# A change to a kernel

A Trainium2 kernel in Tile. Each change is traced through the code before it is run; then its result is given, and at the end why.

## The inputs

From the reference program:

~~~python
D_MODEL = 2048
BATCH = 1
SEQ = 512
DEPTH = 2
N_A_LAYERS = DEPTH // 2
N_B_LAYERS = DEPTH - N_A_LAYERS
SSM_WIDTH = D_MODEL // 2
SSM_GROUP = 16
SSM_GROUPS = SSM_WIDTH // SSM_GROUP
SSM_STATE = 64
DT_MIN = 0.001
DT_MAX = 0.1
N_HEADS = 16
HEAD_DIM = 128
N_KV_HEADS = 4
HEADS_PER_KV = N_HEADS // N_KV_HEADS
ATTN_WIDTH = N_HEADS * HEAD_DIM
KV_WIDTH = N_KV_HEADS * HEAD_DIM
N_BRANCH = 3
CMP_BLOCK = 32
CMP_STRIDE = 16
SEL_BLOCK = 64
N_SELECT = 16
WINDOW = 512
Q_BLOCK = 64
B_IN_WIDTH = ATTN_WIDTH * (1 + N_BRANCH) + N_BRANCH * N_HEADS
LN_EPS = 1e-5
DEEPNORM_ALPHA = (2 * DEPTH) ** 0.25
DEEPNORM_BETA = (8 * DEPTH) ** -0.25
MASK_VALUE = -1e30
FORCE_SCORE = 1e6
kernel_name = "yoco_s5_nsa_deepnorm_trunk"
~~~

The reference program's inputs, by name, type and shape:

~~~text
x: float32 [1, 512, 2048]
a_w_in: float32 [1, 2048, 2048]
a_lam_re: float32 [1, 64, 64]
a_lam_im: float32 [1, 64, 64]
a_log_dt: float32 [1, 64]
a_b_re: float32 [1, 64, 64, 16]
a_b_im: float32 [1, 64, 64, 16]
a_c_re: float32 [1, 64, 16, 64]
a_c_im: float32 [1, 64, 16, 64]
a_d: float32 [1, 1024]
a_w_glu: float32 [1, 1024, 1024]
a_b_glu: float32 [1, 1024]
a_w_out: float32 [1, 1024, 2048]
kv_w: float32 [2048, 3072]
cmp_pos_k: float32 [32, 128]
cmp_w1_k: float32 [4096, 128]
cmp_w2_k: float32 [128, 128]
cmp_pos_v: float32 [32, 128]
cmp_w1_v: float32 [4096, 128]
cmp_w2_v: float32 [128, 128]
b_w_in: float32 [1, 2048, 8240]
b_w_out: float32 [1, 2048, 2048]
ln_g: float32 [2, 2048]
ln_b: float32 [2, 2048]
~~~

## The kernel

This version passes the check below. Parts that the changes do not touch are left out, as marked.

~~~python
import math
from collections import deque
from contextlib import ExitStack
import numpy as np
import concourse.bass as bass
import concourse.tile as tile
from concourse import mybir
from concourse.masks import make_identity
F32 = mybir.dt.float32
F32R = mybir.dt.float32r
I32 = mybir.dt.int32
AF = mybir.ActivationFunctionType
OP = mybir.AluOpType
AX = mybir.AxisListType
PSUM = bass.MemoryType.PSUM
DRAM = bass.MemoryType.DRAM
T = 512
D = 2048
KD = D // 128
E = 1024
KE = E // 128
G = 64
GP = 8
L = 8
NCH = T // L
NH = 16
NKV = 4
ALPHA = 4.0 ** 0.25
LN_EPS = 1e-5
NEG = -1e30
MAGIC = 12582912.0
class Weights:
    RAW, HL = 3, 3
    def __init__(self, nc, pool, units):
        self.nc, self.pool, self.units = nc, pool, units
        self.extra, self.side, self.whole = {}, {}, set()
        self.pool_units = set()
        self.raw, self.hl = {}, {}
        self.nd = self.ns = 0
    def _dma(self):
        i = self.nd
        ap = self.units[i]
        t = self.pool.tile([128, 1024], F32, tag="wr", name="wr", bufs=self.RAW)
        n = ap.shape[1]
        self.nc.sync.dma_start(t[:, :n], ap)
        self.raw[i] = t
        self.nd += 1
    def _split(self):
# ... lines 49 to 51 left out
        if i in self.side:
            pool, k = self.side[i]
            t = pool.tile([128, k, 2 * (n // k)], F32R, name="wside")
# ... lines 55 to 61 left out
        pool, tag, bufs = self.extra.get(i, (self.pool, "", self.HL))
        hl = pool.tile([128, 2, 1024], F32R, tag="hl" + tag, name="hl", bufs=bufs)
# ... lines 64 to 69 left out
    def ahead(self, i, loads=RAW - 1):
        i = min(i, len(self.units) - 1)
        while self.ns <= i:
            while self.nd <= min(self.ns + loads, len(self.units) - 1):
                self._dma()
            self._split()
        while self.nd <= min(self.ns + loads, len(self.units) - 1):
            self._dma()
    def get(self, i, ahead=2, loads=RAW - 1):
        self.ahead(i + ahead, loads)
        return self.hl.pop(i)
class Background:
    def __init__(self, lanes, in_turn=False):
        self.order = (lambda i: i) if in_turn else (lambda i: self.ready[i])
        self.lanes = [deque() for _ in range(lanes)]
        self.ready = [0] * lanes
        self.now = 0
    def add(self, lane, gen):
        self.lanes[lane].append(gen)
# ... lines 89 to 102 left out
    def step(self):
        for lane in sorted(range(len(self.lanes)), key=self.order):
            if self.advance(lane):
                return True
        return False
    def tick(self, n=3, most=1):
        self.now += n
        for lane in sorted(range(len(self.lanes)), key=self.order):
            if self.ready[lane] <= self.now and self.advance(lane):
                most -= 1
                if not most:
                    return
    def drain(self):
        while self.step():
            pass
        assert not any(self.lanes)
GAP = 18
REST = 21
GS = (12, 24, 24, 24, 24, 21, 24)
GC = (18, 18, 18)
GV = (24, 24, 24, 24, 24, 24)
LANES = (0, 2, 3, 1)
TICK = (3, 1)
def emit(tc, A, out):
    nc = tc.nc
    V, S, P, PE, SP = nc.vector, nc.scalar, nc.gpsimd, nc.tensor, nc.sync
    units, index = [], {}
    def add_units(name, ap, lo=0):
        for i in range(ap.shape[0]):
            index[name, i] = len(units)
            units.append(ap[i])
    units += [A["w_in_a"][0][:, :512], A["w_in_a"][0][:, 512:]] + [A["w_in_a"][i] for i in range(1, 8)]
    for what in L0_TILES:
# ... lines 136 to 142 left out
    for what in seq:
# ... lines 144 to 155 left out
    with ExitStack() as top:
        const = top.enter_context(tc.tile_pool(name="const", reuse_waits="tile", bufs=1))
        wp = top.enter_context(tc.tile_pool(name="wp", reuse_waits="tile", bufs=1))
        xp = top.enter_context(tc.tile_pool(name="xp", reuse_waits="tile", bufs=1))
        dram = top.enter_context(tc.tile_pool(name="dram", bufs=1, space=DRAM))
        W = Weights(nc, wp, units)
        c = Core(tc, A, W, index, const, xp)
        c.scope, c.dram = top, dram
        sz_d = dram.tile([KE, 128, T], F32, name="sz_d")
        x1_d = dram.tile([4, 128, D], F32, name="x1_d")
        y_d = dram.tile([NH, 128, T], F32, name="y_d")
# ... lines 167 to 173 left out
        with ExitStack() as sc:
            y.pool = sc.enter_context(tc.tile_pool(name="yr", reuse_waits="tile", bufs=5, side="right"))
            project_out(c, sc, index["b_w_out"], OUT1, NH, y.h, y.l, y.prep, x1_d, A["ln_g"][1], A["ln_b"][1], out, False)
class Core:
    def __init__(self, tc, A, W, index, const, xp):
        self.tc, self.nc, self.A, self.W, self.index, self.xp = tc, tc.nc, A, W, index, xp
        self.ident = const.tile([128, 128], F32, name="ident")
        make_identity(self.nc, self.ident)
    def mm3(self, o, sh, sl, mh, ml, start, stop):
        PE = self.nc.tensor
        PE.matmul(o, sh, mh, start=start, stop=False)
        PE.matmul(o, sh, ml, start=False, stop=False)
        PE.matmul(o, sl, mh, start=False, stop=stop)
    def split(self, src, h, l):
        self.nc.scalar.copy(h, src)
        self.nc.vector.tensor_tensor(l, src, h.bitcast(F32), OP.subtract)
def horner(V, out, x, c):
    V.tensor_scalar(out, x, c[-1], None, OP.mult)
    for k in range(len(c) - 2, -1, -1):
        V.scalar_tensor_tensor(out, out, c[k], x, OP.add, OP.mult)
# ... lines 194 to 244 left out
def paced(gen, gap):
    for _ in gen:
        yield gap
PAD = 16 * (L - 1)
class S5:
    def __init__(self, c, sc, gT, bg):
        tc = c.tc
        self.bg, self.U = bg, {}
        self.u_d = c.dram.tile([8, GP, 16, L, NCH], F32, name="u_d")
        self.y_d = c.dram.tile([8, L, 16, GP, NCH], F32, name="ys_d")
        self.c, self.tc, self.nc, self.A, self.ident, self.gT = c, tc, tc.nc, c.A, c.ident, gT
        self.p1 = sc.enter_context(tc.tile_pool(name="s5p", reuse_waits="tile", bufs=1, side="right"))
        self.tb = sc.enter_context(tc.tile_pool(name="s5t", reuse_waits="tile", bufs=1, side="right"))
        self.ps = sc.enter_context(tc.tile_pool(name="s5ps", reuse_waits="tile", bufs=1, space=PSUM, side="right"))
        self.tab, self.raw, self.rot = {}, {}, {}
        self.summed = self.done = -1
        self.AC = None
        self.banks = False
        self.k_d = c.dram.tile([8, GP, 16, PAD + 128], F32, name="k_d")
        zero = self.tb.tile([64, PAD], F32, tag="ta", name="zero")
        self.nc.gpsimd.memset(zero, 0.0)
        self.nc.gpsimd.dma_start(self.k_d[:, :, :, :PAD].rearrange("t g c n -> (t g) c n"),
                                 zero.unsqueeze(1).to_broadcast([64, 16, PAD]))
    def load(self, ct):
        if ct >= 8 or ct in self.raw:
            return
        raw = self.tb.tile([128, 4, GP, 16], F32, tag="raw", name="raw", bufs=2)
        self.nc.gpsimd.dma_start(raw, self.A["bc"][ct])
        dk = self.tb.tile([16, GP, 16], F32, tag="dk", name="dk", bufs=2)
        self.nc.gpsimd.dma_start(dk, self.A["d"][ct].partition_broadcast(16))
        self.raw[ct] = raw, dk
    def params(self):
        nc, A, p1 = self.nc, self.A, self.p1
        V, S, P, SP = nc.vector, nc.scalar, nc.gpsimd, nc.sync
        scratch = self.tb.tile([128, 18, G], F32, tag="ta", name="scratch")
        pw = self.tb.tile([128, 17 * G], F32, tag="tb", name="pw")
        slot = iter(range(18))
        def new(nm):
            return scratch[:, next(slot)]
        lr, li, ld = new("lr"), new("li"), new("ld")
        for h in range(2):
# ... lines 286 to 288 left out
        sg = p1.tile([128, 1], F32, name="sg")
        V.memset(sg[0:64], 1.0)
        V.memset(sg[64:128], -1.0)
        self.sg = sg
# ... lines 293 to 306 left out
        X = pw[:, 512:].rearrange("p (g n) -> p g n", n=9)
        Y = p1.tile([128, G, 9], F32, name="Y")
        Xs = p1.tile([128, G, 9], F32, name="Xs")
# ... lines 310 to 322 left out
        cr = p1.tile([128, G], F32, name="cr")
        sci = p1.tile([128, G], F32, name="sci")
# ... lines 325 to 335 left out
        for lo, n in ((1, 1), (1, 2), (1, 4)):
# ... lines 337 to 340 left out
            if n > 1:
                xm, ym = xm.to_broadcast(shp), ym.to_broadcast(shp)
            t1 = pw[:, 0:256].rearrange("p (g n) -> p g n", n=4)[:, :, :n]
            t2 = pw[:, 256:512].rearrange("p (g n) -> p g n", n=4)[:, :, :n]
            dst = slice(m + 1, m + 1 + n)
            V.tensor_tensor(t1, xa, xm, OP.mult)
            V.tensor_tensor(t2, ya, ym, OP.mult)
            V.tensor_tensor(X[:, :, dst], t1, t2, OP.subtract)
            V.tensor_tensor(t1, xa, ym, OP.mult)
            V.tensor_tensor(t2, ya, xm, OP.mult)
            V.tensor_tensor(Y[:, :, dst], t1, t2, OP.add)
            yield
        V.tensor_scalar(Xs, X, sg, None, OP.mult)
        self.Y, self.Xs = Y, Xs
        yield
        m8 = p1.tile([128, G], F32, name="m8")
# ... lines 357 to 361 left out
    def turns(self, cs, sn, c, u0, u1, u2, u3, d, e):
        P, p1 = self.nc.gpsimd, self.p1
        AC = p1.tile([128, 6, G], F32, name="AC")
        AS = p1.tile([128, 6, G], F32, name="AS")
        c0, s0 = cs, sn
        for j in range(1, 9):
            dc, ds_ = (AC[:, j - 3], AS[:, j - 3]) if j >= 3 else ((u0, u1) if j == 1 else (u2, u3))
            P.tensor_tensor(c, c0, s0, OP.subtract)
            P.tensor_tensor(d, c0, s0, OP.add)
            P.tensor_tensor(e, c0, s0, OP.mult)
            P.tensor_tensor(dc, c, d, OP.mult)
            P.tensor_scalar(ds_, e, 2.0, None, OP.mult)
            c0, s0 = dc, ds_
            yield TPACE
            if j < 3:
                continue
            P.tensor_tensor(c, dc, dc, OP.mult)
            P.tensor_tensor(d, ds_, ds_, OP.mult)
            P.tensor_tensor(c, c, d, OP.add)
            P.tensor_scalar(c, c, -0.5, 1.5, OP.mult, OP.add)
            P.tensor_tensor(dc, dc, c, OP.mult)
            P.tensor_tensor(ds_, ds_, c, OP.mult)
            yield TPACE
        P.tensor_scalar(AS, AS, self.sg, None, OP.mult)
        self.AC, self.AS = AC, AS
        yield 1
    def rotation(self, ct):
        P, tb = self.nc.gpsimd, self.tb
        gs = slice(ct * GP, ct * GP + GP)
        C, Sn = (tb.tile([128, GP, NCH], F32, tag=n, name=n, bufs=2) for n in ("C", "Sn"))
        t1 = tb.tile([128, GP, 32], F32, tag="rt1", name="rt1")
        t2 = tb.tile([128, GP, 32], F32, tag="rt2", name="rt2")
        P.memset(C[:, :, 0:1], 1.0)
        P.memset(Sn[:, :, 0:1], 0.0)
        for m in range(6):
            n = 1 << m
            ac = self.AC[:, m, gs].unsqueeze(2)
            as_ = self.AS[:, m, gs].unsqueeze(2)
            if n == 1:
                P.tensor_copy(C[:, :, 1:2], ac)
                P.tensor_copy(Sn[:, :, 1:2], as_)
                continue
            ac, as_ = ac.to_broadcast([128, GP, n]), as_.to_broadcast([128, GP, n])
            a, b = t1[:, :, :n], t2[:, :, :n]
            P.tensor_tensor(a, C[:, :, :n], ac, OP.mult)
            P.tensor_tensor(b, Sn[:, :, :n], as_, OP.mult)
            P.tensor_tensor(C[:, :, n:2 * n], a, b, OP.subtract)
            P.tensor_tensor(a, C[:, :, :n], as_, OP.mult)
            P.tensor_tensor(b, Sn[:, :, :n], ac, OP.mult)
            P.tensor_tensor(Sn[:, :, n:2 * n], a, b, OP.add)
        self.rot[ct] = C, Sn
    def tables(self, ct):
        nc, tb = self.nc, self.tb
        V, S, P, PE, SP = nc.vector, nc.scalar, nc.gpsimd, nc.tensor, nc.sync
        gs = slice(ct * GP, ct * GP + GP)
        t = {}
        def new(nm, shape, bufs=1, tag=None):
            t[nm] = tb.tile([128] + shape, F32, tag=tag or nm, name=nm, bufs=bufs)
            return t[nm]
        self.load(ct)
        raw, dk = self.raw.pop(ct)
        R1, R2, D1, D2 = (raw[:, i] for i in range(4))
        sh = [128, GP, 16]
        cr = self.cr[:, gs].unsqueeze(2).to_broadcast(sh)
        sci = self.sci[:, gs].unsqueeze(2).to_broadcast(sh)
        B1, B2 = new("B1", [GP, 16]), new("B2", [GP, 16])
        ta, tb_ = new("ta", [GP, 9, 16]), new("tb", [GP, 9, 16])
        u, v = ta[:, :, 0], tb_[:, :, 0]
        V.tensor_tensor(u, R1, cr, OP.mult)
# ... lines 431 to 438 left out
        kd = tb.tile([16, GP, 16], F32, tag="kd", name="kd")
# ... lines 440 to 442 left out
        W1 = new("W1", [GP, 9, 16], 2)
        V.tensor_tensor(ta, self.Xs[:, gs].unsqueeze(3).to_broadcast(s9), D1.unsqueeze(2).to_broadcast(s9), OP.mult)
        yield
        V.tensor_tensor(tb_, self.Y[:, gs].unsqueeze(3).to_broadcast(s9), D2.unsqueeze(2).to_broadcast(s9), OP.mult)
        self.load(ct + 1)
        yield
        V.tensor_tensor(W1, ta, tb_, OP.subtract)
        yield
        Q, qb = (z[:, :, 0:8].rearrange("p g k c -> p g (k c)").rearrange("p g (c s) -> p g c s", s=L)
                 for z in (ta, tb_))
        s8 = [128, GP, 16, 8]
        V.tensor_tensor(Q, self.Xs[:, gs, 0:8].unsqueeze(2).to_broadcast(s8), B1s.unsqueeze(3).to_broadcast(s8), OP.mult)
        yield
        V.tensor_tensor(qb, self.Y[:, gs, 0:8].unsqueeze(2).to_broadcast(s8), B2s.unsqueeze(3).to_broadcast(s8), OP.mult)
        yield
        kp = tb.tile([16, GP, L, 16], F32, tag="kp", name="kp")
        kps = self.ps.tile([16, GP * 128], F32, tag="y", name="kps")
        for g in range(GP):
            PE.matmul(kps[:, g * 128:g * 128 + 128], B1[:, g], W1[:, g, 0:8], start=True, stop=True)
        S.copy(kp, kps.rearrange("p (g j c) -> p g j c", g=GP, j=L))
        yield
        V.tensor_tensor(Q, Q, qb, OP.subtract)
        yield
        V.tensor_tensor(kp[:, :, 0], kp[:, :, 0], kd, OP.add)
# ... lines 467 to 470 left out
        for g in range(GP):
            band = self.k_d[ct, g, 0, 0:128].unsqueeze(0)
            SP.dma_start(Tz[:, g].rearrange("p t c -> p (t c)"),
                         bass.AP(band.tensor, band.offset, [[n, 16], [16, L], [1, 128]]))
        Bst = new("Bst", [GP, 128])
        for half in range(2):
            qps = self.ps.tile([128, 4, 128], F32, tag="tp", name="qps", bufs=2)
# ... lines 478 to 482 left out
    def bring(self, ct):
        SP = self.nc.sync
        yield 12
        while self.summed < ct - 2:
            yield False
        U = self.tb.tile([128, GP, NCH], F32, tag="U", name="U", bufs=2)
        SP.dma_start(U, self.u_d[ct].rearrange("g c s k -> (c s) g k"))
        self.U[ct] = U
        yield 2
    def land(self, ct):
        yield 12
        self.nc.sync.dma_start(self.gT[:, ct].rearrange("p (s k) -> p s k", s=L),
                                self.y_d[ct].rearrange("s c g k -> (c g) s k"))
        yield 12
        self.done = ct
        yield 2
    def apply(self, ct):
        nc, tb = self.nc, self.tb
        V, S, P, PE, SP = nc.vector, nc.scalar, nc.gpsimd, nc.tensor, nc.sync
        U, t = self.U.pop(ct), self.tab.pop(ct)
        C, Sn = self.rot.pop(ct)
        def swap(z, by):
            zs = tb.tile([128, GP, NCH], F32, tag="sw", name="sw")
            by.dma_start(zs[0:64], z[64:128])
            by.dma_start(zs[64:128], z[0:64])
            return zs
        s1 = self.ps.tile([128, GP, NCH], F32, tag="s1", name="s1", bufs=2)
        for g in range(GP):
            PE.matmul(s1[:, g], t["Bst"][:, g], U[:, g], start=True, stop=True)
        e1 = tb.tile([128, GP, NCH], F32, tag="e1", name="e1")
        e2 = tb.tile([128, GP, NCH], F32, tag="e2", name="e2")
        H = tb.tile([128, GP, NCH], F32, tag="H", name="H")
        S.copy(e2, s1)
        s2 = swap(e2, S)
        V.tensor_tensor(e1, s1, C, OP.mult)
        M8 = tb.tile([128, GP, NCH], F32, tag="M8", name="M8")
        V.memset(M8[:, :, 0:1], 0.0)
        S.copy(M8[:, :, 1:], self.m8[:, ct * GP:ct * GP + GP].unsqueeze(2).to_broadcast([128, GP, NCH - 1]))
        yield
        V.tensor_tensor(e2, s2, Sn, OP.mult)
        V.tensor_tensor(e1, e1, e2, OP.add)
        def fl(z):
            return z.rearrange("p g k -> p (g k)")
        V.tensor_tensor_scan(fl(H), fl(M8), fl(e1), 0.0, OP.mult, OP.add)
        Hs = swap(H, SP)
        n = NCH - 1
        V.memset(e1[:, :, 0:1], 0.0)
        V.tensor_tensor(e1[:, :, 1:], H[:, :, :n], C[:, :, :n], OP.mult)
        yield
        V.tensor_tensor(e2[:, :, 1:], Hs[:, :, :n], Sn[:, :, :n], OP.mult)
        V.tensor_tensor(e1[:, :, 1:], e1[:, :, 1:], e2[:, :, 1:], OP.subtract)
        yield
        ys = self.ps.tile([128, GP, NCH], F32, tag="s1", name="yps", bufs=2)
        for g in range(GP):
            PE.matmul(ys[:, g], t["Tz"][:, g].rearrange("p t c -> p (t c)"), U[:, g], start=True, stop=False)
            PE.matmul(ys[:, g], t["W1"][:, g, 1:9].rearrange("p t c -> p (t c)"), e1[:, g], start=False, stop=True)
        self.summed = ct
        gy = tb.tile([128, GP, NCH], F32, tag="gy", name="gy")
        S.activation(gy, ys, AF.Gelu_apprx_tanh)
        S.dma_start(self.y_d[ct].rearrange("s c g k -> (s c) g k"), gy)
        self.bg.add(2, self.land(ct))
        yield
    def chain(self):
        yield from paced(self.params(), PACE)
        t, p = self.tables(0), self.tables(1)
        n = 0
        for what in START:
            if what == "r":
                while self.AC is None:
                    yield False
                self.rotation(len(self.rot))
            elif what == "t":
                while n == 6 and not self.banks:
                    yield False
                next(t)
                n += 1
            elif what == "p":
                next(p)
            yield SLOT
        for ct in range(8):
            while ct not in self.U:
                yield False
            a = self.apply(ct)
            t = p
            p = self.tables(ct + 2) if ct < 6 else iter(())
            for what in CYCLE:
                if what == "r" and ct < 6:
                    self.rotation(ct + 2)
                elif what in "atp":
                    next({"a": a, "t": t, "p": p}[what], None)
                yield SLOT
XL_DVE = (0, 1, 10, 11, 12, 13, 14, 15)
TPACE = 4
PACE = 10
EARLY = 2
ESPLIT = -4
UA = 1
SLOT = 3
START = 'tttttr.t.tttpp.tpr.p'
CYCLE = 'att.ttarattp.p.pp.a'
L0_TILES = [('u', 4), ('z', 0), ('u', 5), ('z', 1), ('u', 6), ('z', 2), ('z', 3), ('u', 7), ('z', 4), ('z', 5), ('z', 6), ('z', 7)]
def layer0_in(c, sc, sz_d):
    tc, nc, A, W, index, mm3, split = c.tc, c.nc, c.A, c.W, c.index, c.mm3, c.split
    V, S, P, PE, SP = nc.vector, nc.scalar, nc.gpsimd, nc.tensor, nc.sync
    xh = c.xp.tile([128, KD, T], F32R, tag="xh", name="xh")
    xl = c.xp.tile([128, KD, T], F32R, tag="xl", name="xl")
    left = ExitStack()
    g_p = left.enter_context(tc.tile_pool(name="gp", reuse_waits="tile", bufs=1))
    gT = g_p.tile([128, KE, T], F32, name="gT")
    pj = left.enter_context(tc.tile_pool(name="pj", reuse_waits="tile", bufs=2, space=PSUM))
    right = ExitStack()
    st = right.enter_context(tc.tile_pool(name="st", reuse_waits="tile", bufs=1, side="right"))
    bg = Background(3)
    s5 = S5(c, right, gT, bg)
    def z_out(n, ps):
        z = st.tile([128, T], F32, tag="z", name="z", bufs=2)
        S.activation(z, ps, AF.Tanh, scale=0.5)
        V.scalar_tensor_tensor(z, z, 1.0, ps, OP.add, OP.mult)
        SP.dma_start(sz_d[n], z)
    def u_out(n, ps):
        S.copy(gT[:, n].rearrange("p (s k) -> p s k", s=L), ps.rearrange("p (k s) -> p s k", s=L)[:, ::-1])
    def u_back(n):
        S.dma_start(s5.u_d[n].rearrange("g c s k -> (g c) (s k)"), gT[:, n])
        bg.add(1, s5.bring(n))
    def by_time(a):
        return a.rearrange("p (s k) -> p k s", s=L)
    def split_g(k):
        split(by_time(gT[:, k]), *(z.rearrange("p (k s) -> p k s", s=L) for z in gs[k]))
    spare = ("xr", "U", "U", "e1", "e2", "H")
    xr = {}
    def load_x(k):
        if k < KD:
            i = k % len(spare)
            pool = st if i == 0 else s5.tb
            xr[k] = pool.tile([128, T], F32, tag=spare[i], name="xr", bufs=spare.count(spare[i]))
            SP.dma_start(xr[k], A["xT"][k])
    bg.add(0, s5.chain())
    pss = [pj.tile([128, T], F32, tag="ps", name="ps") for _ in range(2)]
    pss += [s5.ps.tile([128, T], F32, tag="tp", name="ps", bufs=2) for _ in range(2)]
# ... lines 622 to 625 left out
    for u, ks in enumerate([(0,), (1,)] + [(k, k + 1) for k in range(2, KD, 2)]):
        h, l = W.get(u, 0, 1)
        for k in ks:
            load_x(k + 3)
            x = xr.pop(k)
            S.copy(xh[:, k], x)
            (V if k in XL_DVE else P).tensor_tensor(xl[:, k], x, xh[:, k].bitcast(F32), OP.subtract)
            if k == ks[-1]:
                W.ahead(u + 1)
# ... lines 635 to 645 left out
    s5.banks = True
    gs = [tuple(g_p.tile([128, T], F32R, tag=f"g{k}{z}", name="g") for z in "hl") for k in range(EARLY)]
    for what in L0_TILES:
# ... lines 649 to 651 left out
        ps = pj.tile([128, T], F32, tag="ps", name="ps")
# ... lines 653 to 665 left out
    gh = c.xp.tile([128, KE, T], F32R, tag="xh", name="gh")
    gl = c.xp.tile([128, KE, T], F32R, tag="xl", name="gl")
    gs += [(gh[:, k], gl[:, k]) for k in range(EARLY, KE)]
    pss, hls = [], []
    for n in range(2):
        pss.append(pj.tile([128, T], F32, tag="ps", name="ps"))
# ... lines 672 to 684 left out
    c.first = c.scope.enter_context(tc.tile_pool(name="first", reuse_waits="tile", bufs=1, side="right")).tile([128, 2, T], F32, name="first")
    yscope = ExitStack()
    y_p = yscope.enter_context(tc.tile_pool(name="yp", reuse_waits="tile", bufs=1, side="right"))
    yh = y_p.tile([128, KE, T], F32R, name="yh")
    yl = y_p.tile([128, KE, T], F32R, name="yl")
    gt = left.enter_context(tc.tile_pool(name="gst", reuse_waits="tile", bufs=2))
    bias = gt.tile([128, KE], F32, name="bias", bufs=1)
# ... lines 692 to 694 left out
    def load_z(n):
        if n < KE:
            zs[n] = gt.tile([128, T], F32, tag="z", name="z", bufs=3)
            SP.dma_start(zs[n], sz_d[n])
    load_z(0)
    load_z(1)
    for n in range(KE):
# ... lines 702 to 704 left out
        else:
            h, l = W.get(index["w_glu", n])
            ps = pj.tile([128, T], F32, tag="ps", name="ps")
# ... lines 708 to 713 left out
        sig = gt.tile([128, T], F32, tag="sig", name="sig")
# ... lines 715 to 721 left out
def project_out(c, sc, u0, steps, K, yh, yl, prep, x_res, ln_g, ln_b, x_out, turn):
    tc, nc, W, mm3, split, ident = c.tc, c.nc, c.W, c.mm3, c.split, c.ident
    V, S, P, PE, SP = nc.vector, nc.scalar, nc.gpsimd, nc.tensor, nc.sync
    st = sc.enter_context(tc.tile_pool(name="ost", reuse_waits="tile", bufs=1))
    pj = sc.enter_context(tc.tile_pool(name="opj", reuse_waits="tile", bufs=6, space=PSUM))
    pt = sc.enter_context(tc.tile_pool(name="opt", reuse_waits="tile", bufs=2, space=PSUM))
    n_u = K // 2
    u1 = u0 + len(steps) * n_u
# ... lines 730 to 733 left out
    gb = st.tile([128, D], F32, name="gb")
    bb = st.tile([128, D], F32, name="bb")
    P.dma_start(gb, ln_g.partition_broadcast(128))
    P.dma_start(bb, ln_b.partition_broadcast(128))
    v = st.tile([128, 4, D], F32, name="v")
    stats = st.tile([128, 4, 4, 6], F32, name="stats")
    mv = st.tile([128, 4, 2], F32, name="mv")
    rs = st.tile([128, 4, 3], F32, name="rs")
    eps = st.tile([128, 1], F32, name="eps")
# ... lines 743 to 747 left out
    def load_res():
        if xq:
            cc, t = xq.pop(0)
            xr = st.tile([128, 512], F32, tag="xr", name="xr", bufs=3)
            SP.dma_start(xr, x_res[t, :, cc * 512:cc * 512 + 512])
            res[cc, t] = xr
    for _ in range(3):
        load_res()
    def add(cc, t, ps):
        cs = slice(cc * 512, cc * 512 + 512)
        V.scalar_tensor_tensor(v[:, t, cs], res.pop((cc, t)), ALPHA, ps, OP.mult, OP.add)
        V.bn_stats(stats[:, t, cc], v[:, t, cs])
        load_res()
    if turn:
        xh = c.xp.tile([128, KD, T], F32R, tag="xh", name="x1h")
        xl = c.xp.tile([128, KD, T], F32R, tag="xl", name="x1l")
    turned = [0] * 4
    fg = FG[turn]
    def finish(t):
# ... lines 767 to 769 left out
        vs, gs, bs = ([z[:, cc * 512:cc * 512 + 512] for cc in range(4)] for z in (v[:, t], gb, bb))
# ... lines 771 to 810 left out
        for cc in range(4):
            tp = pt.tile([128, 4, 128], F32, name="tp")
# ... lines 813 to 820 left out
    def done(cc, t, ps):
        add(cc, t, ps)
        if cc == 3:
            bg.add(t, finish(t))
            bg.advance(t)
    for step, (cc, tiles) in enumerate(steps):
        us = u0 + step * n_u
        ps = {t: pj.tile([128, 512], F32, tag="ps", name="ps") for t in tiles}
        def part(u, t, h, l):
            for k2 in range(2):
                k = 2 * u + k2
                ks = slice(k2 * 512, k2 * 512 + 512)
                ts = slice(t * 128, t * 128 + 128)
                mm3(ps[t], yh[:, k, ts], yl[:, k, ts], h[:, ks], l[:, ks], k == 0, k == K - 1)
                bg.tick(3, 2)
# ... lines 836 to 856 left out
    ps = [pj.tile([128, T], F32, tag="ps", name="ps") for _ in range(2)]
# ... lines 858 to 872 left out
POUT = 0
FG = {True: (9, 1, 9, 6), False: (4, 3)}
LN_HOW = {True: ('pddp', 'dppd', 'mdmm', 'dmmm'), False: ('ppdd', 'ppdd', 'ppdd', 'pddd')}
OPOOL = (0, 1, 2, 3)
TWO = 11
YOUT = 1
def layer1_sequence():
    def kv(c, g):
        return ("kv", c, g)
# ... lines 882 to 896 left out
OFF = {3: 0, 2: 512, 1: 896}
SCORES = (
# ... lines 899 to 906 left out
class Attention:
    def __init__(self, c, sc, y_d):
# ... lines 909 to 911 left out
        self.st = sc.enter_context(tc.tile_pool(name="ast", reuse_waits="tile", bufs=1, side="right"))
        self.pp = sc.enter_context(tc.tile_pool(name="aps", reuse_waits="tile", bufs=1, space=PSUM, side="right"))
        nc, st = tc.nc, self.st
        V, P = nc.vector, nc.gpsimd
        self.causal = st.tile([128, 128], F32, name="causal")
        P.memset(self.causal, 0.0)
        P.affine_select(out=self.causal, in_=self.causal, pattern=[[-1, 128]], compare_op=OP.is_ge, fill=NEG,
                        base=0, channel_multiplier=1)
        self.cadd = st.tile([128, 4, 32], F32, name="cadd")
        self.cval = st.tile([128, 4, 32], F32, name="cval")
# ... lines 922 to 925 left out
        self.gate = st.tile([128, 4, 48], F32, name="gate")
# ... lines 927 to 933 left out
    def gates(self, gt):
        yield
        gps = self.pp.tile([128, 4, 96], F32, tag="pt", name="gps", bufs=2)
        for t in range(4):
            self.nc.tensor.transpose(gps[:, t], gt[:, t * 128:t * 128 + 128], self.ident[0:96, 0:96])
        self.nc.vector.tensor_copy(self.gate, gps[:, :, 0:48])
        self.nc.vector.tensor_tensor(self.gate, self.gate, gps[:, :, 48:96], OP.add)
        self.nc.scalar.activation(self.gate, self.gate, AF.Tanh, scale=0.5)
        self.nc.vector.tensor_scalar(self.gate, self.gate, 1.0, 0.25, OP.add, OP.mult)
        yield
    def need(self, cond):
        while not cond():
            yield False
    def kc_tiles(self, c, pool):
        V, S, P, SP = self.nc.vector, self.nc.scalar, self.nc.gpsimd, self.nc.sync
        self.cp = pool
        kh = pool.tile([128, 16, 130], F32R, tag=f"kch{c}", name="kch")
        kl = pool.tile([128, 16, 130], F32R, tag=f"kcl{c}", name="kcl")
        pos = pool.tile([128, 32], F32, tag=f"pos{c}", name="pos")
# ... lines 953 to 955 left out
        w2 = pool.tile([128, 128], F32, tag=f"w2{c}", name="w2")
        P.dma_start(w2, self.A["cmp_w2"][c])
        w2h = pool.tile([128, 128], F32R, tag=f"w2h{c}", name="w2h")
        w2l = pool.tile([128, 128], F32R, tag=f"w2l{c}", name="w2l")
# ... lines 960 to 962 left out
    def ready(self, what):
        if what[0] == "q":
            return what[1] < 3 or self.scored >= what[1] - 3
        if what[0] == "z":
            return what[2] < 2 or (what[1], what[2] - 2) not in self.z
        return what[1] < 2 or what[2] < 2 or self.past_v.get(what[2] - 2, 0) == 8
    def kc_in(self, c, g, ps):
        kh, kl = self.kc[c]
        self.split(ps.rearrange("p (m r) -> p r m", r=16),
                   *(z[:, :, 1:129].rearrange("p r (m g) -> p r m g", g=NKV)[:, :, :, g] for z in (kh, kl)))
    def compress(self, c, i, W, u):
        PE = self.nc.tensor
        kh, kl = self.kc[c]
        if i == 0:
            self.cps[c] = self.pp.tile([128, 2, 2, 128], F32, tag=f"o{c}", name="cps")
# ... lines 978 to 989 left out
    def compress_end(self, c):
        V, S, P, PE = self.nc.vector, self.nc.scalar, self.nc.gpsimd, self.nc.tensor
        st, cp, mm3, split = self.st, self.cp, self.mm3, self.split
        o = self.cps.pop(c)
        a = cp.tile([126, 2, 128], F32, tag="ca", name="ca")
# ... lines 995 to 997 left out
        ap = self.pp.tile([128, 2, 126], F32, tag="pt", name="cap", bufs=2)
        for half in range(2):
            PE.transpose(ap[:, half], a[:, half], self.ident[0:126, 0:126])
        at = cp.tile([128, 126], F32, tag="cat", name="cat")
        b = cp.tile([128, 1], F32, tag="cb", name="cb")
        t = cp.tile([128, NKV, 32], F32, tag="ct", name="ct")
# ... lines 1004 to 1009 left out
        th = cp.tile([128, NKV, 3, 32], F32R, tag="cth", name="cth")
        tl = cp.tile([128, NKV, 3, 32], F32R, tag="ctl", name="ctl")
# ... lines 1012 to 1016 left out
        p2 = self.pp.tile([128, 4, 128], F32, tag="pt", name="p2", bufs=2)
        if c == 0:
            mm3(p2[:, 0], w2h, w2l, th[:, :, 0], tl[:, :, 0], True, True)
            kc = st.tile([128, NKV, 2, 32], F32R, name="kcmp")
# ... lines 1021 to 1024 left out
        else:
# ... lines 1026 to 1028 left out
            vc = st.tile([96, NKV, 128], F32R, name="vcmp")
# ... lines 1030 to 1033 left out
    def kcmp_in(self, g):
        if self.kcmp is not None:
            for z in range(2):
                self.nc.gpsimd.tensor_copy(self.keys[g][z][:, T:T + 32], self.kcmp[:, g, z])
    def kv_in(self, c, g, ps):
        st, S = self.st, self.nc.scalar
        if c % 2 == 0:
            if g not in self.keys:
                self.keys[g] = [st.tile([128, 2 * T + 32], F32R, tag=f"keys{z}", name="keys", bufs=2) for z in "hl"]
# ... lines 1043 to 1050 left out
        vt = st.tile([128, T], F32, tag="vt", name="vt", bufs=2)
        S.copy(vt, ps)
        def turn():
            yield
            tp = self.pp.tile([128, 4, 128], F32, tag="pt", name="tp", bufs=2)
            for i in range(4):
                self.nc.tensor.transpose(tp[:, i], vt[:, i * 128:i * 128 + 128], self.ident)
            vh = st.tile([128, 4, 128], F32R, tag=f"vh{c}", name="vh", bufs=2)
            vl = st.tile([128, 4, 128], F32R, tag=f"vl{c}", name="vl", bufs=2)
            self.split(tp, vh, vl)
            self.kv[c, g] = (vh, vl)
            yield
        return turn()
    def q_in(self, h, ps):
        st = self.wk
        qh = st.tile([128, T], F32R, tag="qh", name="qh", bufs=3)
        ql = st.tile([128, T], F32R, tag="ql", name="ql", bufs=3)
        self.nc.scalar.activation(qh, ps, AF.Copy, scale=SCALE)
        self.nc.vector.scalar_tensor_tensor(ql, ps, SCALE, qh.bitcast(F32), OP.mult, OP.subtract)
        self.q[h] = (qh, ql)
    def z_in(self, b, h, ps):
        z = self.wk.tile([128, T], F32, tag=f"z{b}", name="z", bufs=2)
        self.nc.scalar.activation(z, ps, AF.Tanh, scale=0.5)
        self.nc.vector.scalar_tensor_tensor(z, z, 1.0, ps, OP.add, OP.mult)
        self.z[b, h] = z
    def add(self, b, h, o):
        V, P = self.nc.vector, self.nc.gpsimd
        z = self.z.pop((b, h))
        if h not in self.y:
            y = self.wk.tile([128, T], F32, tag="y", name="y", bufs=2)
            self.y[h] = [y, 1]
            V.tensor_tensor(y, o, z, OP.mult)
            return
        y = self.y[h]
        V.tensor_tensor(z, o, z, OP.mult)
        P.tensor_tensor(y[0], y[0], z, OP.add)
        y[1] += 1
        if y[1] == 3:
            (P if YOUT else self.nc.sync).dma_start(self.y_d[h], y[0])
    def room(self, b, h):
        return (b, h) in self.z and self.turn(h)
    def turn(self, h):
        return h < 2 or self.y[h - 2][1] == 3
    def scores(self, h):
        V, S = self.nc.vector, self.nc.scalar
        st, pp = self.wk, self.pp
# ... lines 1097 to 1101 left out
        pc = st.tile([128, 4, 32], F32, tag="pc", name="pc", bufs=2)
        m = st.tile([128, 2, 4], F32, tag="m", name="m", bufs=2)
        for gap, (b, blocks, last) in zip(GS, SCORES):
            yield from self.need(lambda: all(self.past_p[i] >= h - len(b) for i in b))
            for i in b:
                if len(b) > 1:
                    if i == 1:
                        first = st.tile([128, 2, 128], F32, tag="p0", name="p0", bufs=2)
                    self.p[h, i] = {0: first[:, i - 1]}
                    self.sums[h, i] = st.tile([128, 4], F32, tag=f"r{i}", name="r", bufs=2)
                elif 1 not in self.p[h, i]:
                    p = st.tile([128, 1152], F32, tag=f"p{i}", name="p")
                    self.p[h, i].update({j: p[:, OFF[j]:OFF[j] + 128 * (j + 1)] for j in (1, 2, 3)})
            s = pp.tile([128, 512], F32, tag="s", name="s", bufs=2)
# ... lines 1116 to 1141 left out
    def exp(self, h, b, i, s, m):
        self.nc.vector.tensor_reduce(m[:, b - 1, i:i + 1], s, AX.X, OP.max, negate=True)
        self.nc.scalar.activation(self.p[h, b][i], s, AF.Exp, bias=m[:, b - 1, i:i + 1],
                                  accum_out=self.sums[h, b][:, i:i + 1])
    def cmp(self, h):
        V, S, P, PE, SP = self.nc.vector, self.nc.scalar, self.nc.gpsimd, self.nc.tensor, self.nc.sync
        st, pp, mm3, split, ident = self.wk, self.pp, self.mm3, self.split, self.ident
# ... lines 1149 to 1151 left out
        p3 = st.tile([128, 4, 3, 32], F32, tag="p3", name="p3")
        m = st.tile([128, 4], F32, tag="mc", name="mc")
        r = st.tile([128, 4], F32, tag="rc", name="rc")
        sh = [128, 4, 32]
# ... lines 1156 to 1164 left out
        sh = [128, 4, 3, 32]
# ... lines 1166 to 1168 left out
        tp = pp.tile([128, 512], F32, tag="pt", name="tp", bufs=2)
        for i in range(4):
            PE.transpose(tp[0:96, 128 * i:128 * i + 128], p3[:, i].rearrange("p z n -> p (z n)"), ident)
        ph = st.tile([96, 512], F32R, name="pch")
# ... lines 1173 to 1176 left out
        slot = self.outs.pop()
        o = pp.tile([128, T], F32, tag=f"o{slot}", name="o")
# ... lines 1179 to 1182 left out
    def full(self, h, b):
        V, S, P, PE, SP = self.nc.vector, self.nc.scalar, self.nc.gpsimd, self.nc.tensor, self.nc.sync
        st, pp, mm3, split, ident = self.wk, self.pp, self.mm3, self.split, self.ident
# ... lines 1186 to 1197 left out
        for j in range(5):
            if j < 4:
                n = 128 * (4 - j)
                tp = pp.tile([128, 512], F32, tag="pt", name="tp", bufs=2)
# ... lines 1202 to 1204 left out
                ph = st.tile([128, 512], F32R, tag=f"ph{b}", name="ph", bufs=2)
                pl = st.tile([128, 512], F32R, tag=f"pl{b}", name="pl", bufs=2)
# ... lines 1207 to 1210 left out
            if j > 0:
                if o is None:
                    yield from self.need(lambda: self.outs and self.turn(h))
                    slot = self.outs.pop()
                    o = pp.tile([128, T], F32, tag=f"o{slot}", name="o")
# ... lines 1216 to 1223 left out
SCALE = 128.0 ** -0.5
def layer1_in(c, sc, seq, xh, xl, y_d):
    tc, nc, A, W, index, mm3, split = c.tc, c.nc, c.A, c.W, c.index, c.mm3, c.split
    V, S, P, PE, SP = nc.vector, nc.scalar, nc.gpsimd, nc.tensor, nc.sync
    pj = sc.enter_context(tc.tile_pool(name="pj1", reuse_waits="tile", bufs=2, space=PSUM))
    at = Attention(c, sc, y_d)
# ... lines 1230 to 1232 left out
    cp = cscope.enter_context(tc.tile_pool(name="cmpp", reuse_waits="tile", bufs=1))
# ... lines 1234 to 1238 left out
    for what in seq[2:]:
        u0 = index[what]
        if what[0] == "gate":
            w = W.get(u0)
            ps = pj.tile([128, T], F32, tag="ps", name="ps")
# ... lines 1244 to 1249 left out
            gt = cp.tile([96, T], F32, name="gt")
# ... lines 1251 to 1260 left out
        ps = pj.tile([128, T], F32, tag="ps", name="ps")
# ... lines 1262 to 1268 left out
        if what == ("q", 0):
            bg.drain()
            cscope.close()
            at.wk = sc.enter_context(tc.tile_pool(name="awk", reuse_waits="tile", bufs=1))
# ... lines 1273 to 1293 left out
class Heads:
    def __init__(self, c, y_d, first):
        self.c, self.y_d, self.first, self.yr, self.pool = c, y_d, first, {}, None
        for k in range(4):
            self.load(k)
    def load(self, k):
        if k < NH:
            self.yr[k] = self.first.tile([128, T], F32, tag=("qh", "ql")[k % 2], name="yr", bufs=3) if k < 4 else \
                self.pool.tile([128, T], F32, tag="yr", name="yr")
            self.c.nc.sync.dma_start(self.yr[k], self.y_d[k])
    def begin(self):
        self.h = self.c.xp.tile([128, NH, T], F32R, tag="xh", name="y1h")
        self.l = self.c.xp.tile([128, NH, T], F32R, tag="xl", name="y1l")
        for k in range(2):
            self.split(k)
    def split(self, k):
        self.c.split(self.yr.pop(k), self.h[:, k], self.l[:, k])
    def prep(self, k):
        self.load(k + 4)
        if k >= 2:
            self.split(k)
def tiles_by_column(w):
    K, N = w.shape
    return np.ascontiguousarray(
        w.reshape(K // 1024, 8, 128, N // 128, 128).transpose(3, 0, 2, 1, 4)).reshape(-1, 128, 1024)
def tiles_by_row(w):
    K, N = w.shape
    return np.ascontiguousarray(
        w.reshape(K // 256, 2, 128, N // 512, 512).transpose(3, 0, 2, 1, 4)).reshape(-1, 128, 1024)
def layout(x, a_w_in, a_lam_re, a_lam_im, a_log_dt, a_b_re, a_b_im, a_c_re, a_c_im, a_d, a_w_glu, a_b_glu, a_w_out,
           kv_w, cmp_pos_k, cmp_w1_k, cmp_w2_k, cmp_pos_v, cmp_w1_v, cmp_w2_v, b_w_in, b_w_out, ln_g, ln_b):
    def both(p, q):
        return np.concatenate([p, q], 0)
# ... lines 1327 to 1355 left out
def build(nc, arrays):
    A = {n: nc.dram_tensor(n, a.shape, mybir.dt.from_np(a.dtype), kind="ExternalInput").ap()
         for n, a in arrays.items()}
    out = nc.dram_tensor("out", (4, 128, D), F32, kind="ExternalOutput").ap()
    with tile.TileContext(nc) as tc:
        with tc.manual_schedule():
            emit(tc, A, out)
def kernel(**inputs):
    import concourse.bacc as bacc
    from concourse.bass_utils import run_bass_kernel_spmd
    arrays = {n: np.ascontiguousarray(a) for n, a in
              layout(**{n: np.asarray(a) for n, a in inputs.items()}).items()}
    nc = bacc.Bacc("TRN2", target_bir_lowering=False, num_devices=1)
    build(nc, arrays)
    r = run_bass_kernel_spmd(nc, [arrays], core_ids=[0])
    return r.results[0]["out"].reshape(1, T, D)
~~~

## The check

Each version is built for the chip and then run in the instruction-level simulator with its race detector on. The run must end, and the outputs must be finite and agree with the reference within bounds. A version can fail by a data race, a semaphore race, a deadlock, NaN or inf, wrong values, a read of memory that it has not written, or a refusal by the build. The simulator fills memory that was never written with NaN and refuses most reads of bytes that still belong to an earlier tile. Tile gives a tile its slot at its first write; tiles of one tag take their slots in the order in which the code first writes them, while other ready work may be reordered; a deadlock over slots is found when the kernel is built.

## Change 1, to the kernel above

~~~diff
--- before.py
+++ after.py
@@ -258,7 +258,7 @@
         self.ps = sc.enter_context(tc.tile_pool(name="s5ps", reuse_waits="tile", bufs=1, space=PSUM, side="right"))
         self.tab, self.raw, self.rot = {}, {}, {}
         self.summed = self.done = -1
-        self.AC = None
+        self.turned = False
         self.banks = False
         self.k_d = c.dram.tile([8, GP, 16, PAD + 128], F32, name="k_d")
         zero = self.tb.tile([64, PAD], F32, tag="ta", name="zero")
@@ -361,11 +361,15 @@
         yield
     def turns(self, cs, sn, c, u0, u1, u2, u3, d, e):
         P, p1 = self.nc.gpsimd, self.p1
-        AC = p1.tile([128, 6, G], F32, name="AC")
-        AS = p1.tile([128, 6, G], F32, name="AS")
+        R = p1.tile([128, 2, 2, G, 8], F32, name="R")
+        self.R = R
+        P.memset(R[:, 0, :, :, 0], 1.0)
+        P.memset(R[:, 1, :, :, 0], 0.0)
         c0, s0 = cs, sn
         for j in range(1, 9):
-            dc, ds_ = (AC[:, j - 3], AS[:, j - 3]) if j >= 3 else ((u0, u1) if j == 1 else (u2, u3))
+            h, at = divmod(j - 3, 3)
+            dc, ds_ = (R[:, 0, h, :, 1 << at], R[:, 1, h, :, 1 << at]) if j >= 3 else \
+                ((u0, u1) if j == 1 else (u2, u3))
             P.tensor_tensor(c, c0, s0, OP.subtract)
             P.tensor_tensor(d, c0, s0, OP.add)
             P.tensor_tensor(e, c0, s0, OP.mult)
@@ -382,33 +386,38 @@
             P.tensor_tensor(dc, dc, c, OP.mult)
             P.tensor_tensor(ds_, ds_, c, OP.mult)
             yield TPACE
-        P.tensor_scalar(AS, AS, self.sg, None, OP.mult)
-        self.AC, self.AS = AC, AS
+        tmp = self.tb.tile([128, 2, G, 3], F32, tag="rt1", name="rtmp")
+        for n in (2, 4):
+            sh = [128, 2, G, n - 1]
+            C, Sn = (R[:, i, :, :, 1:n] for i in range(2))
+            Co, So = (R[:, i, :, :, n + 1:2 * n] for i in range(2))
+            cn, sn_ = (R[:, i, :, :, n:n + 1].to_broadcast(sh) for i in range(2))
+            t = tmp[:, :, :, :n - 1]
+            P.tensor_tensor(Co, C, cn, OP.mult)
+            P.tensor_tensor(t, Sn, sn_, OP.mult)
+            P.tensor_tensor(Co, Co, t, OP.subtract)
+            P.tensor_tensor(So, Sn, cn, OP.mult)
+            P.tensor_tensor(t, C, sn_, OP.mult)
+            P.tensor_tensor(So, So, t, OP.add)
+            yield TPACE
+        P.tensor_scalar(R[:, 1], R[:, 1], self.sg, None, OP.mult)
+        self.turned = True
         yield 1
     def rotation(self, ct):
         P, tb = self.nc.gpsimd, self.tb
         gs = slice(ct * GP, ct * GP + GP)
         C, Sn = (tb.tile([128, GP, NCH], F32, tag=n, name=n, bufs=2) for n in ("C", "Sn"))
-        t1 = tb.tile([128, GP, 32], F32, tag="rt1", name="rt1")
-        t2 = tb.tile([128, GP, 32], F32, tag="rt2", name="rt2")
-        P.memset(C[:, :, 0:1], 1.0)
-        P.memset(Sn[:, :, 0:1], 0.0)
-        for m in range(6):
-            n = 1 << m
-            ac = self.AC[:, m, gs].unsqueeze(2)
-            as_ = self.AS[:, m, gs].unsqueeze(2)
-            if n == 1:
-                P.tensor_copy(C[:, :, 1:2], ac)
-                P.tensor_copy(Sn[:, :, 1:2], as_)
-                continue
-            ac, as_ = ac.to_broadcast([128, GP, n]), as_.to_broadcast([128, GP, n])
-            a, b = t1[:, :, :n], t2[:, :, :n]
-            P.tensor_tensor(a, C[:, :, :n], ac, OP.mult)
-            P.tensor_tensor(b, Sn[:, :, :n], as_, OP.mult)
-            P.tensor_tensor(C[:, :, n:2 * n], a, b, OP.subtract)
-            P.tensor_tensor(a, C[:, :, :n], as_, OP.mult)
-            P.tensor_tensor(b, Sn[:, :, :n], ac, OP.mult)
-            P.tensor_tensor(Sn[:, :, n:2 * n], a, b, OP.add)
+        t = tb.tile([128, GP, NCH], F32, tag="rt1", name="rt1")
+        sh = [128, GP, 8, 8]
+        (cb, ca), (sb, sa) = ((self.R[:, i, 0, gs].unsqueeze(2).to_broadcast(sh),
+                               self.R[:, i, 1, gs].unsqueeze(3).to_broadcast(sh)) for i in range(2))
+        Cv, Sv, tv = (z.rearrange("p g (a b) -> p g a b", a=8) for z in (C, Sn, t))
+        P.tensor_tensor(Cv, ca, cb, OP.mult)
+        P.tensor_tensor(tv, sa, sb, OP.mult)
+        P.tensor_tensor(C, C, t, OP.subtract)
+        P.tensor_tensor(Sv, sa, cb, OP.mult)
+        P.tensor_tensor(tv, ca, sb, OP.mult)
+        P.tensor_tensor(Sn, Sn, t, OP.add)
         self.rot[ct] = C, Sn
     def tables(self, ct):
         nc, tb = self.nc, self.tb
@@ -459,6 +468,8 @@
         kps = self.ps.tile([16, GP * 128], F32, tag="y", name="kps")
         for g in range(GP):
             PE.matmul(kps[:, g * 128:g * 128 + 128], B1[:, g], W1[:, g, 0:8], start=True, stop=True)
+            if g == 3:
+                yield
         S.copy(kp, kps.rearrange("p (g j c) -> p g j c", g=GP, j=L))
         yield
         V.tensor_tensor(Q, Q, qb, OP.subtract)
@@ -509,6 +520,8 @@
         s1 = self.ps.tile([128, GP, NCH], F32, tag="s1", name="s1", bufs=2)
         for g in range(GP):
             PE.matmul(s1[:, g], t["Bst"][:, g], U[:, g], start=True, stop=True)
+            if g == 3:
+                yield
         e1 = tb.tile([128, GP, NCH], F32, tag="e1", name="e1")
         e2 = tb.tile([128, GP, NCH], F32, tag="e2", name="e2")
         H = tb.tile([128, GP, NCH], F32, tag="H", name="H")
@@ -536,8 +549,10 @@
         for g in range(GP):
             PE.matmul(ys[:, g], t["Tz"][:, g].rearrange("p t c -> p (t c)"), U[:, g], start=True, stop=False)
             PE.matmul(ys[:, g], t["W1"][:, g, 1:9].rearrange("p t c -> p (t c)"), e1[:, g], start=False, stop=True)
+            if g % 2 and g < 7:
+                yield
         self.summed = ct
-        gy = tb.tile([128, GP, NCH], F32, tag="gy", name="gy")
+        gy = tb.tile([128, GP, NCH], F32, tag="H", name="gy")
         S.activation(gy, ys, AF.Gelu_apprx_tanh)
         S.dma_start(self.y_d[ct].rearrange("s c g k -> (s c) g k"), gy)
         self.bg.add(2, self.land(ct))
@@ -545,17 +560,16 @@
     def chain(self):
         yield from paced(self.params(), PACE)
         t, p = self.tables(0), self.tables(1)
-        n = 0
         for what in START:
             if what == "r":
-                while self.AC is None:
+                while not self.turned:
                     yield False
                 self.rotation(len(self.rot))
             elif what == "t":
-                while n == 6 and not self.banks:
+                next(t)
+            elif what == "b":
+                while not self.banks:
                     yield False
-                next(t)
-                n += 1
             elif what == "p":
                 next(p)
             yield SLOT
@@ -572,14 +586,14 @@
                     next({"a": a, "t": t, "p": p}[what], None)
                 yield SLOT
 XL_DVE = (0, 1, 10, 11, 12, 13, 14, 15)
-TPACE = 4
+TPACE = 2
 PACE = 10
 EARLY = 2
 ESPLIT = -4
 UA = 1
 SLOT = 3
-START = 'tttttr.t.tttpp.tpr.p'
-CYCLE = 'att.ttarattp.p.pp.a'
+START = 'ttttttrb..........tttttppprp'
+CYCLE = 'aattattttatppapaaapr'
 L0_TILES = [('u', 4), ('z', 0), ('u', 5), ('z', 1), ('u', 6), ('z', 2), ('z', 3), ('u', 7), ('z', 4), ('z', 5), ('z', 6), ('z', 7)]
 def layer0_in(c, sc, sz_d):
     tc, nc, A, W, index, mm3, split = c.tc, c.nc, c.A, c.W, c.index, c.mm3, c.split
@@ -608,12 +622,12 @@
         return a.rearrange("p (s k) -> p k s", s=L)
     def split_g(k):
         split(by_time(gT[:, k]), *(z.rearrange("p (k s) -> p k s", s=L) for z in gs[k]))
-    spare = ("xr", "U", "U", "e1", "e2", "H")
+    spare = ("z", "z", "U", "U", "e1", "e2", "H")
     xr = {}
     def load_x(k):
         if k < KD:
             i = k % len(spare)
-            pool = st if i == 0 else s5.tb
+            pool = st if i < 2 else s5.tb
             xr[k] = pool.tile([128, T], F32, tag=spare[i], name="xr", bufs=spare.count(spare[i]))
             SP.dma_start(xr[k], A["xT"][k])
     bg.add(0, s5.chain())
~~~

### Trace

1. The hunks in order.
   - `self.AC = None` becomes `self.turned = False`.
   - `turns`: AC and AS are replaced by `R` [128,2,2,G,8] in `s5p`. A tail fills entries 3, 5, 6, 7 through `rtmp`, tag "rt1".
   - `rotation`: six doublings become one outer product. Tag "rt1" grows and "rt2" goes.
   - `tables`: one yield inside the kps matmuls (tag "y").
   - `apply`: one yield inside the s1 matmuls, three inside the ys matmuls (tag "s1"). `gy` takes tag "H".
   - `chain`: flag `turned`, letter "b" for banks, new START, CYCLE and TPACE.
   - `load_x`: `spare` has seven entries, two of them tag "z" of `st`.

2. Who writes R? The memsets fill index 0 of both halves of cos and sin. For j=3, divmod(0,3)=(0,0) gives index 1 of h=0. j=4 gives 2, j=5 gives 4, j=6 gives h=1 index 1, j=8 gives h=1 index 4. For j=1 the conditional takes `(u0, u1)`, so `1 << at` with at=1 is not used. The tail with n=2 reads 1:2 and 2:3 and writes 3:4. With n=4 it reads 1:4 and 4:5 and writes 5:8. All of 0..7 are written before `self.turned = True`.

3. Is the arithmetic right? `Co = C*cn - Sn*sn_` and `So = Sn*cn + C*sn_` are the angle sums. h=0 holds b units for b=0..7, and h=1 holds 8a units, since j=6 is three doublings past j=3. The sign is applied once, over R[:, 1], after the tail. In `rotation`, `sa*sb` carries sg squared = 1 and the sine carries sg once, which is what the old doubling produced. Only entries 3, 5, 6, 7 lack renormalisation, and each is a product of at most three normalised factors, so rounding stays small.

4. Shapes: `R[:, i, 0, gs]` is [128,8,8]. `unsqueeze(2)` spreads it over a, and `unsqueeze(3)` on h=1 spreads over b. `Cv` is [128,8,8,8] with k=8a+b, 512 elements = NCH*GP. Three free dims are also what `s9` and `s8` use in tensor_tensor. Everything is SBUF on GpSimd and PSUM is not involved. Outputs that overlap an input (`C, C, t`) overlap it exactly. All operands cover the same partitions, so no Q7 core reads another core's partitions, the case the Trainium skill's GPSIMD reference warns about.

5. Could "rt1" be held by someone? `rtmp` is 2*64*3*4 = 1536 bytes and `t` is 2048. `rotation(0)` runs only after `turned`, thus after the last read of `rtmp`. c, d and e are not touched after the j loop, so even a tag shared with them would have no later read. Where turns' arguments live is left out in `params`. TPACE 2 only makes that generator advance sooner.

6. Do the generator counts match? Old START has 10 t's and 4 p's, and old CYCLE has 6 t's, 4 p's and 4 a's, so `tables` took 10 nexts. It now has one more yield, hence 11. New START has 6+5 = 11 t's and 3+1 = 4 p's. New CYCLE has a at places 1,2,5,10,14,16,17,18 = 8, t at 3,4,6,7,8,9,11 = 7, p at 12,13,15,19 = 4, r at 20. 4+7 = 11, so no bare `next` runs past the end. `apply` had 4 yields and gains 1+3, so 8, and `summed` is set in the eighth.

7. Banks: the old guard stood before the seventh t. Now six t's run, then r, then b. The new yield cannot move anything into the first six steps, so no kps or qps write comes before `s5.banks = True` that did not before.

8. Single-buffer tags across the new interleave. "Bst": apply(ct) reads it at places 1 and 2, while tables(ct+1) writes it in its last steps, places 9 to 11. "ta" and "tb": the p steps of ct+2 start at place 12, after the last t. W1 has 2 slots, and table ct+2 takes ct's. With a left-out yield count of one, that write is p4 at place 19, after the last ys read at 18; a larger count puts it later still. Tz's buffers are left out. The distance from the step that loads Tz to the last ys group is nine places in both orders (10 to 19, now 9 to 18 under the same count).

9. C and Sn have 2 slots. rotation(ct+2) at place 20 follows every read by apply(ct), and rotation(ct+1) was emitted one cycle before. For ct=0, START made 0 and 1. For ct=6 and 7 no r or p acts. U: `bring` waits on `summed >= ct - 2`, set only after the final ys matmul, so the split of ys exposes no slot.

10. Do the split matmuls break accumulation? ys[:, g] opens with start=True and closes with stop=True before any yield; the yields come after g=1, 3, 5. By the Trainium skill's PSUM page a first_mm clears the bank's bits and not data, so finished groups keep their values. Other work interleaved uses "tp", "y" or pj banks. s1 and ys take the two "s1" slots, and the next s1 waits for the Gelu.

11. `gy` on "H": H is read by two SP DMAs and by the V multiply into e1. gy's first write waits for them, and all of them precede ys through e1. The next scan into H waits for the ACT DMA of gy. That DMA waits only on work issued before the scan, so no cycle forms.

12. load_x: k mod 7 gives z for 0,1,7,8,14,15, U for 2,3,9,10, e1 for 4,11, e2 for 5,12, H for 6,13. At k=8 the load of 11 reuses e1 from x[4], already split. Tag "z" has bufs=2 and [128,T] in both users, and z_out begins after these splits.

13. Space: R is 8192 against 3072, +5120. rt1+rt2 is 2048 before and after. gy is -2048 and xr is -2048. Net +1024 bytes.
    - Visible left side: ident 512, wr 12288, hl 24576, xh+xl 65536, gT 16384, g 8192 = 127488.
    - `s5p`: 32+4608+768+8192 = 13600.
    - `st`: 4096.
    - `s5t`: ta, tb 9216; raw 4096; dk 1024; C, Sn 8192; rt1 2048; B1, B2 1024; kd 512; W1 9216; kp, Tz, Bst 12288; U 4096; sw 2048; e1, e2, H, M8 8192 = 61952.
    - Sum 207136 of about 212,800, or 211232 if Tz has two slots.

    It fits on what is printed. Side weight tiles and B1s/B2s are left out, so the margin is thin and not proven.

14. Weighing: no printed line gives a fault. The riskiest new access is the read of R entries 3, 5, 6, 7 in `rotation`, closed by `while not self.turned` after the tail that writes them. The remaining doubts are the 1024 extra bytes (H) and a slot cycle through left-out tile counts (D). The forecast is a pass.

Verdict before the run: it passes the check (chance of passing: 78 in 100).

### Result

The version passed the check. It also gave the right result on a Trainium2 chip.

## Why change 1 passed

A near version deadlocked:

~~~text
DeadlockException: Deadlock detected!
Tile raw_1035 (needed by I-1036, InstDMACopy from kernel.py::272) is waiting for a slot of tag 'raw' (without tag= or offset=, a tile's tag is its name) of pool 's5t' (bufs=2); all of that tag's slots are held by raw_735, raw_898.
Tile kd_857 (needed by I-858, InstTensorTensor from kernel.py::449) is waiting for a slot of tag 'kd' (without tag= or offset=, a tile's tag is its name) of pool 's5t' (bufs=1); all of that tag's slots are held by kd_724.
If the tiles on a line above must be live at the same time, raise bufs= for their tag or give some of them another tag.
  line 1383, in kernel: build(nc, arrays)
[cut]
~~~

From that version to this one:

~~~diff
--- before.py
+++ after.py
@@ -593,6 +593,6 @@
 UA = 1
 SLOT = 3
-START = 'ttttttrb..........tttptptprp'
-CYCLE = 'aattpatttpatptapaaar'
+START = 'ttttttrb..........tttttppprp'
+CYCLE = 'aattattttatppapaaapr'
 L0_TILES = [('u', 4), ('z', 0), ('u', 5), ('z', 1), ('u', 6), ('z', 2), ('z', 3), ('u', 7), ('z', 4), ('z', 5), ('z', 6), ('z', 7)]
 def layer0_in(c, sc, sz_d):
~~~

The fragile place is how two `tables` generators interleave over single-buffer tags, chiefly `kd`, whose tile is `[16, GP, 16]` with no `bufs=`. One generator first writes `kd` early. Its last printed read is the late `V.tensor_tensor(kp[:, :, 0], kp[:, :, 0], kd, OP.add)`.

Eight yields of `tables` are printed, so eleven bare `next` calls imply at least three left-out ones. With one of them before the `kps` matmuls, as the old guard `n == 6` suggests, and the others after the add, the add falls in step 10. The near START `'ttttttrb..........tttptptprp'` runs nine t's, then p. Table 1's `kd` write is then emitted before table 0's add. The near CYCLE has the same fault whatever the left-out yields are: its first p, at place 5, comes when the older table has run only 4+2 = 6 steps, and the eight printed yields before the add put it in step 9 at the earliest.

The message says this: `kd_857`, needed by the InstTensorTensor I-858, waits for the slot held by `kd_724`. The rule, from the code and the message, is that under `tc.manual_schedule()` a later tile's first write must not be emitted before the last read of the tile whose slot it takes, at least where both run on one engine. The line of the `kd` write is left out, so that it runs on the Vector engine like the add is inferred. The blocked queue likely also keeps `raw_735` and `raw_898` unread, so `raw_1035` waits.

The passing START puts all eleven t's before the first p. `CYCLE = 'aattattttatppapaaapr'` has its last t at place 11 and its first p at place 12. That keeps `kd` right, and `ta` and `tb` too.

The trace in hindsight. The forecast was right. Steps 6 and 8 decided it: eleven steps per table, and p only after the last t. Step 8 applied this to "ta" and "tb" and never named `kd`, the tag that the near run shows breaking; the same order covers it. Its "left-out yield count of one" holds only for the yields before the W1 write; in all, eleven steps need at least three.

Step 10 is false in "the next s1 waits for the Gelu". With two "s1" slots, the next `s1` takes the previous `s1`'s slot, freed by `S.copy(e2, s1)` and the multiply into `e1`; the next `ys` is what waits for the Gelu.

The pass settles both doubts of step 14, space and a slot cycle. Steps 5, 8 and 13 leaned on left-out lines.

To carry over. When a change reorders the steps of two interleaved generators that share single-buffer tags under a manual schedule, list every such tag, small ones like `kd` included, and check that the older generator's last read is emitted before the newer one's first write.
